# A change to a kernel

A Trainium2 kernel in raw Bass for eight cores. Each change is traced through the code before it is run; then its result is given, and at the end why.

## The inputs

From the reference program:

~~~python
D_MODEL = 1024
BATCH = 1
SEQ = 16384
DEPTH = 1
HEAD_DIM = 64
ATTN_GROUPS = ((128, 1), (512, 4), (2048, 16))
HEADS_PER_GROUP = 4
N_ATTN_HEADS = HEADS_PER_GROUP * len(ATTN_GROUPS)
ATTN_WIDTH = N_ATTN_HEADS * HEAD_DIM
ATTN_OUT_WIDTH = HEADS_PER_GROUP * HEAD_DIM
POOL_WINDOWS = (2, 4, 8, 16)
POOL_GROUP_WIDTH = D_MODEL // 16
POOL_WIDTH = POOL_GROUP_WIDTH * len(POOL_WINDOWS)
N_BRANCHES = 2
IN_WIDTH = 3 * ATTN_WIDTH + POOL_WIDTH + N_BRANCHES * D_MODEL
FFN_HIDDEN = -(-8 * D_MODEL // (3 * 256)) * 256
ROPE_THETA = 10000.0
EPS = 1e-6
NEG_INF = -1e30
kernel_name = "hybrid_dilated_attn_pool_gated_swiglu"
def setup_inputs(seed: int = 0) -> dict:
    key = jax.random.key(seed)
    ks = jax.random.split(key, 13)
    f32 = jnp.float32
    def w(k, shape, fan_in):
        return jax.random.normal(k, shape, f32) * (fan_in ** -0.5)
    def gain(k, n):
        return 1.0 + 0.1 * jax.random.normal(k, (DEPTH, n), f32)
    return {
        "x": jax.random.normal(ks[0], (BATCH, SEQ, D_MODEL), f32),
        "g_pre_mix": gain(ks[1], D_MODEL),
        "w_in": w(ks[2], (DEPTH, D_MODEL, IN_WIDTH), D_MODEL),
        "w_pool_mix": w(ks[3], (DEPTH, len(POOL_WINDOWS), POOL_GROUP_WIDTH, POOL_GROUP_WIDTH), POOL_GROUP_WIDTH),
        "pool_scale": gain(ks[4], POOL_WIDTH),
        "w_proj_attn": w(ks[5], (DEPTH, ATTN_OUT_WIDTH, D_MODEL), ATTN_OUT_WIDTH),
        "w_proj_pool": w(ks[6], (DEPTH, POOL_WIDTH, D_MODEL), POOL_WIDTH),
        "w_out": w(ks[7], (DEPTH, D_MODEL, D_MODEL), D_MODEL),
        "g_post_mix": gain(ks[8], D_MODEL),
        "g_pre_ffn": gain(ks[9], D_MODEL),
        "w_gate_up": w(ks[10], (DEPTH, D_MODEL, 2 * FFN_HIDDEN), D_MODEL),
        "w_down": w(ks[11], (DEPTH, FFN_HIDDEN, D_MODEL), FFN_HIDDEN),
        "g_post_ffn": gain(ks[12], D_MODEL),
    }
~~~

## The kernel

This version passes the check below. Parts that the changes do not touch are left out, as marked.

~~~python
import numpy as np
import concourse.bass as bass
import concourse.mybir as mybir
from concourse.bass_utils import run_bass_kernel_spmd
F32 = mybir.dt.float32
BF16 = mybir.dt.bfloat16
AF = mybir.ActivationFunctionType
ALU = mybir.AluOpType
NCORES = 8
S = 16384
D = 1024
T = S // NCORES
NT = T // 128
HT = 2048
# ... lines 15 to 17 left out
KB = 1024
# ... lines 19 to 24 left out
class Eng:
# ... lines 26 to 32 left out
    def wait(self, *evs):
        for ev in evs:
            if ev is None:
                continue
            if isinstance(ev, (list, tuple)):
                self.wait(*ev)
                continue
            key = id(ev.sem)
            if self.seen.get(key, 0) >= ev.val:
                continue
            self.seen[key] = ev.val
            sem, val = ev.sem, ev.val
            self.meta.append(("wait", id(sem), val))
            self.ops.append(lambda e, sem=sem, val=val: e.wait_ge(sem, val))
    def op(self, fn, waits=(), signal=True):
        self.wait(*waits)
        if signal:
            self.count += 1
            sem, val = self.sem, self.count
            self.meta.append(("inc", id(sem), 1))
            self.ops.append(lambda e, fn=fn, sem=sem: fn(e).then_inc(sem, 1))
            return Ev(sem, val)
        self.ops.append(lambda e, fn=fn: fn(e))
        return None
    def last(self):
        return Ev(self.sem, self.count) if self.count else None
    def dma(self, out, in_, dsem, waits=(), **kw):
        self.wait(*waits)
        dsem.count += 16
        sem = dsem.sem
        self.meta.append(("inc", id(sem), 16))
        self.ops.append(lambda e, out=out, in_=in_, sem=sem, kw=kw: e.dma_start(out=out, in_=in_, **kw).then_inc(sem, 16))
        return Ev(sem, dsem.count)
# ... lines 66 to 69 left out
class Prog:
# ... lines 71 to 76 left out
        self.sp = Eng("sync")
# ... lines 78 to 88 left out
    def dsem(self, name):
        return DSem(self.new_sem(name))
    def sb(self, name, shape, dtype, off):
        esz = 2 if dtype == BF16 else 4
        n = 1
        for s_ in shape[1:]:
            n *= s_
        assert off % 32 == 0, (name, off)
        assert off + n * esz <= ARENA_BYTES, (name, off, n * esz)
        self.nsb += 1
        return self.nc.alloc_sbuf_tensor_at("%s_%d" % (name, self.nsb), list(shape), dtype, offset=ARENA_BASE + off)
    def barrier(self):
        evs = [e.last() for e in self.cengs]
        for e in self.engs:
            e.wait(*evs)
    def check_deadlock(self):
# ... lines 105 to 107 left out
        while progress:
            progress = False
            for e in self.engs:
                while pos[e.name] < len(e.meta):
                    kind, sid, val = e.meta[pos[e.name]]
                    if kind == "wait":
                        if semv.get(sid, 0) >= val:
# ... lines 115 to 118 left out
                    else:
                        semv[sid] = semv.get(sid, 0) + val
# ... lines 121 to 153 left out
class Ring:
# ... lines 155 to 158 left out
    def get(self):
        k = self.i % len(self.items)
        self.i += 1
        return k, self.items[k], self.free[k]
    def release(self, k, ev):
        self.free[k] = ev
def build_program(taps=(), stop_after=None):
# ... lines 166 to 168 left out
    xh = din("xh", [HT, D])
    xo = din("xo", [T, D])
    wq_d = din("wq", [6, 128, 8, 128])
    wk_d = din("wk", [6, 128, 8, 128])
    wv_d = din("wv", [3, 128, 8, 256])
    wu_d = din("wu", [2, 128, 8, 128])
# ... lines 175 to 187 left out
    rotm_d = din("rotm", [128, 128])
# ... lines 189 to 194 left out
    P = Prog(nc)
    pe, act, dve, pool, sp = P.pe, P.act, P.dve, P.pool, P.sp
    d_tap = P.dsem("d_tap")
    def tap(name, ap):
# ... lines 199 to 204 left out
        for e_ in P.engs:
            e_.wait(evt)
# ... lines 207 to 211 left out
    pscm = nc.psum_tensor("ps", [128, 8, 512], F32)
    ps = pscm.__enter__()
    bank_free = [None] * 8
# ... lines 215 to 221 left out
    rotm = P.sb("rotm", [128, 128], BF16, take(256))
    masks = P.sb("masks", [128, 3, 512], BF16, take(3072))
    cpk = P.sb("cpk", [128, 52], F32, take(208))
    gpre, gffn, pscale, invw = cpk[:, 0:8], cpk[:, 8:16], cpk[:, 16:18], cpk[:, 18:20]
    invc = cpk[:, 20:52].rearrange("p (c t) -> p c t", c=2)
    uh = P.sb("uh", [128, 2, 16], F32, take(128))
# ... lines 228 to 232 left out
    wmixb = P.sb("wmixb", [128, 2, 128], BF16, take(512))
    assert o <= 6 * KB + 512, o
    o = 6 * KB + 512
    R_HT = take(32 * KB)
    R_K = take(35328)
    R_Q = take(24 * KB)
    R_V = take(36480)
    R_W = take(24 * KB)
    R_WS = take(8 * KB)
    R_ST = take(17 * KB)
    R_ZT = take(8 * KB)
    R_YP = take(8 * KB)
    R_PT = take(4 * KB)
    R_END = o
    assert o + 4 * KB <= ARENA_BYTES, o
    hT = P.sb("hT", [128, 8, 2048], BF16, R_HT)
    kT = [P.sb("kT0", [128, 2, 2176], BF16, R_K),
          P.sb("kT1", [128, 2, 2560], BF16, R_K + 8704),
          P.sb("kT2", [128, 2, 4096], BF16, R_K + 8704 + 10240)]
    KOFF = [1920, 1536, 0]
    qT = P.sb("qT", [128, 6, 2048], BF16, R_Q)
    R_X = R_V + 8 * KB
    v_part = [(0, 16, P.sb("vA0", [128, 16, 4, 64], BF16, R_V)), (16, 48, P.sb("vA1", [128, 32, 4, 64], BF16, R_X)),
              (48, 69, P.sb("vA2", [128, 21, 4, 64], BF16, R_X + 16512))]
    def v_blk(blk):
        for lo, hi, t in v_part:
            if lo <= blk < hi:
# ... lines 260 to 266 stand in the diff
    pool.wait(ev_ms1)
    dve.wait(ev_const)
    wqk = P.sb("wqk", [128, 12, 8, 128], BF16, R_W)
    wvr = P.sb("wvr", [128, 3, 8, 256], BF16, R_YP)
    wu_t = [P.sb("wu%d" % i, [128, 8, 128], BF16, R_WS + i * 2 * KB) for i in range(2)]
    wld_ev = {}
    wld_sem = {}
    def wload(group, out, in_, waits=()):
# ... lines 275 to 288 stand in the diff
    rstd_mode = {"act": False}
    def rstd_chain(ev_ss, col):
        if rstd_mode["act"]:
            e1 = act.op(lambda e: e.activation(out=msA[:, col:col + 1], in_=ssA[:, col:col + 1], func=AF.Sqrt, scale=1.0 / D, bias=EPS), waits=[ev_ss])
            return dve.op(lambda e: e.reciprocal(out=rsA[:, col:col + 1], in_=msA[:, col:col + 1]), waits=[e1])
        e1 = pool.op(lambda e: e.tensor_scalar(out=msA[:, col:col + 1], in0=ssA[:, col:col + 1], scalar1=1.0 / D, scalar2=EPS,
# ... lines 295 to 303 stand in the diff
    junk_st = {"i": 0, "ev": [None, None]}
    def sq_accum(in_ap, col, waits, jl=None, st=None):
        jl = junks if jl is None else jl
        st = junk_st if st is None else st
        k = st["i"] % 2
        st["i"] += 1
        ev = act.op(lambda e: e.activation(out=jl[k][:, :], in_=in_ap, func=AF.Square, accum_out=ssA[:, col:col + 1]),
# ... lines 311 to 335 stand in the diff
        jk = junk_st["i"] % 2
        junk_st["i"] += 1
# ... lines 338 to 344 stand in the diff
    def t_rc(i):
        col = xcol[i]
        xrs[i] = dve.op(lambda e: e.reciprocal(out=rsA[:, col:col + 1], in_=msA[:, col:col + 1]), waits=[xss[i]])
    def t_xs(i, on_act):
        xb, buf = x_buf(i)
        b3, col = i % 3, xcol[i]
        dst = xsb[b3][:, :].rearrange("p (a b) -> p a b", a=2)
        if on_act:
            ev = act.op(lambda e: e.activation(out=dst, in_=buf, func=AF.Copy, scale=rsA[:, col:col + 1]), waits=[xrs[i], xsb_free[b3]])
        else:
            ev = dve.op(lambda e: e.tensor_scalar(out=dst, in0=buf, scalar1=rsA[:, col:col + 1], scalar2=None, op0=ALU.mult),
                        waits=[xrs[i], xsb_free[b3]])
        xst_free[xb] = ev
        xsc[i] = ev
    def t_tr(i):
        b3 = i % 3
        k_, bank, fr = tr_ring.get()
        psb = ps[:, bank, :].bitcast(BF16).rearrange("p (k t) -> p k t", k=8)
        pe.wait(xsc[i], fr)
        for k in range(8):
# ... lines 365 to 372 stand in the diff
        bank_free[bank] = ev_ev
        hev[i] = ev_ev
    pj_ring = Ring([2, 3, 4, 5, 6, 7])
    def proj_fm(wfn, rhsfn, n, extra_waits=()):
        k_, bank, fr = pj_ring.get()
        pe.wait(fr, bank_free[bank], *extra_waits)
        ev = None
        for k in range(8):
            ev = pe.op(lambda e, k=k: e.matmul(ps[:, bank, 0:n], lhsT=wfn(k), rhs=rhsfn(k), start=(k == 0), stop=(k == 7)),
                       signal=(k == 7))
        return k_, bank, ev
    RS = R_V + 8 * KB
    cs = [[P.sb("cos%d" % i, [128, 512], F32, RS + i * 4 * KB), P.sb("sin%d" % i, [128, 512], F32, RS + i * 4 * KB + 2 * KB)] for i in range(2)]
    qb_t = [P.sb("qb%d" % i, [128, 512], BF16, RS + 8 * KB + i * KB) for i in range(2)]
    t1_t = [P.sb("t1_%d" % i, [128, 512], F32, RS + 10 * KB + i * 2 * KB) for i in range(2)]
    assert RS + 14 * KB <= R_X + 16512
    t2_t = [P.sb("t2b_%d" % i, [128, 512], F32, R_WS + 4 * KB + i * 2 * KB) for i in range(2)]
    d_cs = [P.dsem("d_cs%d" % i) for i in range(2)]
    cs_free = [None, None]
    cs_left = [0, 0]
    def load_tables(b, col0, nuse):
        assert cs_left[b] == 0
        cs_left[b] = nuse
        sp.dma(cs[b][0][:, :], cos_d[:, col0:col0 + 512], d_cs[b], waits=[cs_free[b]])
        return b, sp.dma(cs[b][1][:, :], sin_d[:, col0:col0 + 512], d_cs[b])
    DIL = (1, 4, 16)
    def q_dst(c, b):
        g = c // 2
        if g == 0:
            return qT[:, c, b * 512:(b + 1) * 512]
        n = 512 // DIL[g]
        return qT[:, c, :].rearrange("p (r L) -> p r L", r=DIL[g])[:, :, b * n:(b + 1) * n]
    def k_dst(g, pr, e0, n):
        if g == 0:
            return kT[0][:, pr, e0 - KOFF[0]:e0 - KOFF[0] + n]
        j0 = (e0 - KOFF[g]) // DIL[g]
        return kT[g][:, pr, :].rearrange("p (r L) -> p r L", r=DIL[g])[:, :, j0:j0 + n // DIL[g]]
    rope_state = {"pending": None, "u": 0, "qb_free": [None, None], "t1_free": [None, None], "t2_free": [None, None]}
    def rope_flush():
        pd = rope_state["pending"]
        rope_state["pending"] = None
        if pd is None:
            return
        (ub, n, g, bankA, kA, evA, ev_qb, csb, t0, ev_cs, dst) = pd
        kB, bankB, frB = pj_ring.get()
        ev_rot = pe.op(lambda e: e.matmul(ps[:, bankB, 0:n], lhsT=rotm[:, :], rhs=qb_t[ub][:, 0:n], start=True, stop=True),
                       waits=[ev_qb, frB, bank_free[bankB], wld_ev["rotm"]])
        rope_state["qb_free"][ub] = ev_rot
        ev_t1 = dve.op(lambda e: e.tensor_tensor(out=t1_t[ub][:, 0:n], in0=ps[:, bankA, 0:n], in1=cs[csb][0][:, t0:t0 + n], op=ALU.mult),
                       waits=[evA, ev_qb, ev_cs, rope_state["t1_free"][ub]])
        ev_t2 = dve.op(lambda e: e.tensor_tensor(out=t2_t[ub][:, 0:n], in0=ps[:, bankB, 0:n], in1=cs[csb][1][:, t0:t0 + n], op=ALU.mult),
                       waits=[ev_rot, rope_state["t2_free"][ub]])
        pj_ring.release(kA, ev_t1)
        bank_free[bankA] = ev_t1
        pj_ring.release(kB, ev_t2)
        bank_free[bankB] = ev_t2
        cs_free[csb] = ev_t2
        cs_left[csb] -= 1
        i0, i1 = t1_t[ub][:, 0:n], t2_t[ub][:, 0:n]
        if g:
            i0, i1 = (t.rearrange("p (j r) -> p r j", r=DIL[g]) for t in (i0, i1))
        ev_o = pool.op(lambda e: e.tensor_tensor(out=dst, in0=i0, in1=i1, op=ALU.add), waits=[ev_t1, ev_t2])
        rope_state["t1_free"][ub] = ev_o
        rope_state["t2_free"][ub] = ev_o
        rope_state["out"] = ev_o
    def rope_unit(chunk, src, n, g, tab, dst, waits, t0=0):
        u = rope_state["u"]
        rope_state["u"] += 1
        ub = u % 2
        k_, bank, ev = proj_fm(lambda k: wqk[:, chunk, k, :], lambda k: src[:, k, :], n, waits)
        ev_qb = act.op(lambda e: e.activation(out=qb_t[ub][:, 0:n], in_=ps[:, bank, 0:n], func=AF.Copy),
                       waits=[ev, rope_state["qb_free"][ub]])
        rope_flush()
        rope_state["pending"] = (ub, n, g, bank, k_, ev, ev_qb, tab[0], t0, tab[1], dst)
    def v_block(wv_tile, g, tok_ap_fn, blk, extra_waits=(), evac="act"):
        k_, bank, fr = pj_ring.get()
        pe.wait(fr, bank_free[bank], *extra_waits)
        ev = None
        for k in range(8):
            ev = pe.op(lambda e, k=k: e.matmul(ps[:, bank, 0:256], lhsT=tok_ap_fn(k), rhs=wv_tile[:, g, k, :], start=(k == 0), stop=(k == 7)),
                       signal=(k == 7))
        src = ps[:, bank, 0:256].rearrange("p (h d) -> p h d", h=4)
        if evac == "act":
            ev2 = act.op(lambda e: e.activation(out=v_blk(blk), in_=src, func=AF.Copy), waits=[ev])
        else:
            ev2 = dve.op(lambda e: e.tensor_copy(out=v_blk(blk), in_=src), waits=[ev])
        pj_ring.release(k_, ev2)
        bank_free[bank] = ev2
        return ev2
    def blk_idx(g, s_, m):
        if g == 0:
            return 48 if m == 0 else m - 1
# ... lines 465 to 559 stand in the diff
        pj_ring.release(k_, ev2)
        bank_free[bank] = ev2
    ev_hTh = pe.last()
    pool.wait(ev_hTh)
# ... lines 564 to 572 stand in the diff
    def u_unit(c, b):
        k_, bank, ev = proj_fm(lambda k: wu_t[c][:, k, :], lambda k: hT[:, k, b * 512:(b + 1) * 512], 512)
        ev2 = act.op(lambda e: e.activation(out=Xc[c][:, 16 + b * 512:16 + (b + 1) * 512], in_=ps[:, bank, 0:512], func=AF.Copy),
                     waits=[ev])
        pj_ring.release(k_, ev2)
        bank_free[bank] = ev2
        ev_X[c].append(ev2)
    wload("masks", masks[:, :, :], masks_d[:, :, :])
# ... lines 581 to 613 stand in the diff
        st = {}
        def y1():
            st[0] = eng.op(lambda e: e.tensor_tensor(out=Y[:, 1:LH], in0=X[:, t0 + 1:t0 + LH], in1=X[:, t0:t0 + LH - 1], op=ALU.add),
                           waits=ev_X[c] + [ev_z0 if c else None, ev_wz[c]])
        def z1():
            p0 = 0 if c else 64
            st[1] = eng.op(lambda e: e.tensor_tensor(out=Z[p0:128, 3:LH], in0=Y[p0:128, 3:LH], in1=Y[p0:128, 1:LH - 2], op=ALU.add), waits=[st[0]])
        def y2():
            st[2] = eng.op(lambda e: e.tensor_tensor(out=Y[:, 7:LH], in0=Z[:, 7:LH], in1=Z[:, 3:LH - 4], op=ALU.add), waits=[st[1]])
        def z2():
            st[3] = eng.op(lambda e: e.tensor_tensor(out=Z[64:128, 15:LH], in0=Y[64:128, 15:LH], in1=Y[64:128, 7:LH - 8], op=ALU.add), waits=[st[2]])
        def mean(p0):
            S = Z if p0 else Y
            p1 = p0 + 64
            ev = dve.op(lambda e: e.scalar_tensor_tensor(out=zT[p0:p1, c, t0:t0 + 1024], in0=S[p0:p1, 16:LH], scalar=invw[p0:p1, c:c + 1],
                                                         in1=X[p0:p1, t0 + 16:t0 + LH], op0=ALU.mult, op1=ALU.subtract), waits=[st[n - 1]])
            if hh == 0:
                ev = dve.op(lambda e: e.tensor_tensor(out=S[p0:p1, 16:32], in0=S[p0:p1, 16:32], in1=invc[p0:p1, c, :], op=ALU.mult), waits=[ev])
                ev = dve.op(lambda e: e.tensor_tensor(out=zT[p0:p1, c, 0:16], in0=S[p0:p1, 16:32], in1=X[p0:p1, 16:32], op=ALU.subtract), waits=[ev])
            ev_wz[c] = ev
# ... lines 634 to 639 stand in the diff
        elif g == 1:
            cols = slice(512 * (m - 1) + s_, 512 * m, 4)
# ... lines 642 to 655 stand in the diff
    def pt_slot(u):
        return u % 3 if u < 18 or u % 3 < 2 else 3
    s_ring = Ring([(0, 1), (2, 3)])
    o_ring = Ring([4, 5])
    pj_ring = Ring([6, 7])
    dve.wait(wld_ev["masks"])
    def kcol(g, s_, slot, prev):
        m = 0 if prev else 1
        if g == 0:
            kb = 4 * s_ + slot + m
            return slice(kb * 128, (kb + 1) * 128), blk_idx(0, 0, kb)
        if g == 1:
            return slice(s_ * 640 + 128 * (slot + m), s_ * 640 + 128 * (slot + m + 1)), blk_idx(1, s_, slot + m)
        r = 4 * s_ + slot
        return slice(r * 256 + 128 * m, r * 256 + 128 * (m + 1)), blk_idx(2, r, m)
    def att_scores(u):
        g, s_, half, pr = units[u]
        ks, (b0, b1), frS = s_ring.get()
        pe.wait(frS, bank_free[b0], bank_free[b1], rope_ev[2 * g + pr], rope_ev[6 + 2 * g + pr])
        for sl in range(2):
            slot = 2 * half + sl
            qs = slice((4 * s_ + slot) * 128, (4 * s_ + slot + 1) * 128)
            for prev in range(2):
                kc, _ = kcol(g, s_, slot, prev)
# ... lines 680 to 685 left out
        ev_e = act.op(lambda e: e.activation(out=PT[k3][:, :, :], in_=ps[:, b0:b0 + 2, :], func=AF.Exp, scale=0.125), waits=[ev, pt_free[k3]])
        s_ring.release(ks, ev_e)
        bank_free[b0] = ev_e
        bank_free[b1] = ev_e
# ... lines 690 to 692 left out
    def att_apply(u):
        g, s_, half, pr = units[u]
        k3 = pt_slot(u)
        ko, bank, frO = o_ring.get()
        pe.wait(frO, bank_free[bank], att_ev[u])
# ... lines 698 to 711 left out
        src = ps[:, bank, :].rearrange("p (n t) -> p n t", n=2)
        if g == 0:
            t0 = s_ * 512 + half * 256
            dst = acc[:, :, pr, t0:t0 + 256]
        elif g == 1:
            dst = acc[:, :, pr, s_ + 1024 * half:1024 * (half + 1):4]
        else:
            src = ps[:, bank, :].rearrange("p (n r a) -> p n r a", n=2, r=2)
            r0 = 4 * s_ + 2 * half
            dst = acc[:, :, pr, :].rearrange("p n (a r) -> p n r a", r=16)[:, :, r0:r0 + 2, :]
        if g == 0:
            ev2 = act.op(lambda e: e.activation(out=dst, in_=src, func=AF.Copy), waits=[ev])
            acc0[0] = ev2
        else:
            ev2 = dve.op(lambda e: e.tensor_tensor(out=dst, in0=src, in1=dst, op=ALU.add), waits=[ev, acc0[0]])
            acc_ev[pr] = ev2
        o_ring.release(ko, ev2)
        bank_free[bank] = ev2
    units = [(g, s_, half, pr) for g in range(2) for s_ in range(4) for half in range(2) for pr in range(2)]
    units += [(2, s_, half, pr) for pr in range(2) for s_ in range(4) for half in range(2)]
    att_ev = {}
    acc0 = [None]
    acc_ev = {}
    oT2 = P.sb("oT2", [128, 2, 2048], BF16, R_Q + 16 * KB)
    ev_oT = {}
    def att_norm(pr, b, eng):
        tok = slice(b * 512, (b + 1) * 512)
        ev_ln = act.op(lambda e: e.activation(out=acc[:, 1, pr, tok], in_=acc[:, 1, pr, tok], func=AF.Ln), waits=[acc_ev[pr]])
        ev_ex = act.op(lambda e: e.activation(out=acc[:, 1, pr, tok], in_=acc[:, 1, pr, tok], func=AF.Exp, scale=-1.0), waits=[ev_ln])
        ev_oT[(pr, b)] = eng.op(lambda e: e.tensor_tensor(out=oT2[:, pr, tok], in0=acc[:, 0, pr, tok], in1=acc[:, 1, pr, tok], op=ALU.mult),
                                waits=[ev_ex, acc_ev[pr], qk_done[pr]])
    wpa = P.sb("wpa", [128, 2, D], BF16, R_YP + 4 * KB)
    wpp = P.sb("wpp", [128, 2, D], BF16, R_PT)
    wgs = [P.sb("wgs%d" % i, [128, 2, 8, 128], BF16, R_ST + 8 * KB + i * 4 * KB) for i in range(2)]
# ... lines 746 to 754 stand in the diff
    for u in range(-1, len(units) + 2):
        if 0 <= u < len(units):
            att_scores(u)
            if u in (39, 47):
                qk_done[u // 40] = pe.last()
# ... lines 760 to 782 stand in the diff
            napp += 1
        if u == 37:
            assert nv == len(v_list)
            ev_v = pe.last()
            wg_ev = [pool.dma(wgs[i][:, :, :, :], wg_d[i], d_wg[i], waits=[ev_wz[1]]) for i in range(2)]
            pool.dma(wpa[:, :, :], wpa_d[:, :, :], d_wm2, waits=[ev_v])
            ev_wp = pool.dma(wpp[:, :, :], wpp_d[:, :, :], d_wm2)
        if u >= 41 and u % 2 == 1 and u < 48:
            att_norm(0, (u - 41) // 2, pool)
    for b in range(4):
        att_norm(1, b, dve if b % 2 == 0 else pool)
    tap("hT", hT[:, :, :])
    tap("qT", qT[:, :, :])
    tap("acc", acc[:, :, :, :])
    tap("ypool", ypool[:, :, :])
    if stop_after == "attn":
# ... lines 799 to 802 left out
    m1 = [P.sb("m1_%d" % i, [128, 512], F32, R_ST + i * 2 * KB) for i in range(2)]
    m2 = [P.sb("m2_%d" % i, [128, 512], F32, R_ST + 4 * KB + i * 2 * KB) for i in range(2)]
    wout = P.sb("wout", [128, 8, D], BF16, R_W)
    gpost = P.sb("gpost", [128, D], F32, R_W + 16 * KB)
    wg_free = [None, None]
    d_wo = P.dsem("d_wo")
# ... lines 809 to 813 left out
    for c in range(8):
        wb = c % 2
        ev_wg = wg_ev[c]
        if 1 <= c < 7:
            wg_ev.append(pool.dma(wgs[(c + 1) % 2][:, :, :, :], wg_d[c + 1], d_wg[(c + 1) % 2], waits=[wg_free[(c + 1) % 2]]))
        if c == 1:
            pool.wait(*ev_oT.values())
            for k in range(8):
                ev_wo = pool.dma(wout[:, k, :], wout_d[:, k, :], d_wo)
            ev_gp = sp.dma(gpost[:, :], gpost_d[:, :], P.dsem("d_gpost"), waits=list(ev_oT.values()))
        for b in range(4):
# ... lines 825 to 828 left out
            pe.wait(frm, bank_free[b1], bank_free[b2], bank_free[b3], bank_free[b4], ev_wg, ev_wp, ev_yp)
# ... lines 830 to 835 left out
            for p_ in range(2):
                pe.wait(ev_oT[(p_, b)])
# ... lines 838 to 844 left out
            ea = act.op(lambda e, ub=ub, b1=b1: e.activation(out=sga[ub][:, :], in_=ps[:, b1, :], func=AF.Sigmoid), waits=[e1, sg_free[ub]])
            eb = act.op(lambda e, ub=ub, b2=b2: e.activation(out=sgp[ub][:, :], in_=ps[:, b2, :], func=AF.Sigmoid), waits=[e2])
            em1 = dve.op(lambda e, ub=ub, b3=b3: e.tensor_tensor(out=m1[ub][:, :], in0=ps[:, b3, :], in1=sga[ub][:, :], op=ALU.mult), waits=[ea, e3, m_free[ub]])
            em2 = dve.op(lambda e, ub=ub, b4=b4: e.tensor_tensor(out=m2[ub][:, :], in0=ps[:, b4, :], in1=sgp[ub][:, :], op=ALU.mult), waits=[eb, e4])
# ... lines 849 to 869 left out
    d_xi = [P.dsem("d_xi%d" % i) for i in range(4)]
    d_x1o = [P.dsem("d_x1o%d" % i) for i in range(3)]
# ... lines 872 to 881 left out
    def wout_stage1(i):
        b = i % 4
        ev_x = sp.dma(xin[b][:, :], xo[i * 128:(i + 1) * 128, :], d_xi[b], waits=[xin_free[b]] + ev_merge)
        kp, pr_, frp = pair_ring.get()
        pe.wait(frp, bank_free[pr_[0]], bank_free[pr_[1]], ev_wo, ev_mT[i // 4])
        ev = None
# ... lines 888 to 913 left out
        bank_free[pr_[0]] = ev_t
        bank_free[pr_[1]] = ev_t
        return (i, b, ev_t, ev_x)
    def wout_stage2add(st):
        (i, b, ev_t, ev_x) = st
        xb = i % 3
        ev_o = add_part(ev_t, xin[b], ev_x, x1b[xb], x1b_free[xb], i % 3)
        xin_free[b] = ev_o
        ev_st = sp.dma(x1s_d[i * 128:(i + 1) * 128, :], x1b[xb][:, :], d_x1o[xb], waits=[ev_o])
# ... lines 923 to 931 left out
    def wout_stage2b2(st):
# ... lines 933 to 937 left out
        k_, bank, fr = tr_ring2.get()
        psb = ps[:, bank, :].bitcast(BF16).rearrange("p (k t) -> p k t", k=8)
        pe.wait(ev_xs, fr, bank_free[bank])
# ... lines 941 to 947 left out
        bank_free[bank] = ev_ev
        h2_ev[i] = ev_ev
    wgu_boot = [P.sb("wgub%d" % i, [128, 2, 8, 128], BF16, R_Q + i * 4 * KB) for i in range(2)]
    d_gub = [P.dsem("d_gub%d" % i) for i in range(2)]
    boot_ev = [pool.dma(wgu_boot[i][:, :, :, :], wgu_d[i], d_gub[i]) for i in range(2)]
    d_wd = P.dsem("d_wd")
    ev_gf = sp.dma(gfin[:, :], gfin_d[:, :], P.dsem("d_gfin"))
# ... lines 955 to 975 left out
    d_gu = [P.dsem("d_gu%d" % i) for i in range(3)]
    gu_free = [None, None, None]
    sa_free = [None, None]
    d_x1i = [P.dsem("d_x1i%d" % i) for i in range(2)]
    d_out = [P.dsem("d_out%d" % i) for i in range(2)]
# ... lines 981 to 988 left out
    def issue_gu(idx):
        hf, j = loads[idx]
        b = idx % 3
        ld_ev[idx] = pool.dma(wgu[b][:, :, :, :], wgu_d[j], d_gu[b], waits=[gu_free[b], ev_wout])
# ... lines 993 to 995 left out
    for hf in range(2):
        for j in range(NJ):
# ... lines 998 to 1004 left out
            for b in range(2):
# ... lines 1006 to 1009 left out
                pe.wait(fra, bank_free[ba], bank_free[bb], ld_ev[idx], [h2_ev[8 * hf + 4 * b + t] for t in range(4)])
# ... lines 1011 to 1018 left out
                es = act.op(lambda e, ub=ub, ba=ba: e.activation(out=sa[ub][:, :], in_=ps[:, ba, :], func=AF.Silu), waits=[e1, sa_free[ub]])
# ... lines 1020 to 1030 left out
        for il in range(8):
            i = hf * 8 + il
            b = i % 2
            ev_x1 = sp.dma(xin[b][:, :], x1s_d[i * 128:(i + 1) * 128, :], d_x1i[b], waits=[xin_free[b], x1_store_ev[i]])
            kp, pr_, frp = pair_ring2.get()
            pe.wait(frp, bank_free[pr_[0]], bank_free[pr_[1]], ev_wd, ev_ff)
# ... lines 1037 to 1049 left out
            ev_out = sp.dma(out_d[i * 128:(i + 1) * 128, :], obuf[b][:, :], d_out[b], waits=[ev_o])
# ... lines 1051 to 1073 left out
def _host_inputs(x, g_pre_mix, w_in, w_pool_mix, pool_scale, w_proj_attn, w_proj_pool, w_out,
# ... lines 1075 to 1078 left out
    def chunks(wcols, n):
        nc_ = wcols.shape[1] // n
        return np.ascontiguousarray(wcols.reshape(8, 128, nc_, n).transpose(2, 1, 0, 3))
    wq = chunks(w_in[:, 0:768], 128)
    wk = chunks(w_in[:, 768:1536], 128)
    wv = chunks(w_in[:, 1536:2304], 256)
    wu = chunks(w_in[:, 2304:2560], 128)
# ... lines 1086 to 1088 left out
    wmix = np.ascontiguousarray(np.asarray(w_pool_mix, f)[0])
# ... lines 1090 to 1103 left out
    pscale = np.ascontiguousarray(np.asarray(pool_scale, f)[0].reshape(2, 128).T)
# ... lines 1105 to 1109 left out
    rotm = np.zeros((128, 128), f)
# ... lines 1111 to 1120 left out
    for c in range(NCORES):
        mH = mP if c > 0 else np.zeros_like(mP)
        masks = np.stack([np.concatenate([mC, mC, m0, m1], axis=1) for m0, m1 in ((mP, mP), (mH, mP), (mH, mH))], axis=1)
        xo = x[c * T:(c + 1) * T]
# ... lines 1125 to 1129 left out
        m.update(xh=np.ascontiguousarray(xh_), xo=np.ascontiguousarray(xo), masks=masks, cpk=np.concatenate([gpre, gffn, pscale, invw, invc.reshape(128, 32)], axis=1),
                 cost=np.ascontiguousarray(C[:, c * T:c * T + HT + T]), sint=np.ascontiguousarray(Sn[:, c * T:c * T + HT + T]))
# ... lines 1132 to 1141 left out
~~~

## The check

Each version is built for the chip and then run in the instruction-level simulator with its race detector on. The run must end, and the outputs must be finite and agree with the reference within bounds. A version can fail by a data race, a semaphore race, a deadlock, NaN or inf, wrong values, a read of memory that it has not written, or a refusal by the build. The simulator fills memory that was never written with NaN and refuses most reads of bytes that still belong to an earlier tile.

## Change 1, to the kernel above

~~~diff
--- before.py
+++ after.py
@@ -260,7 +260,6 @@
                 return t[:, blk - lo, :, :]
     d_c = P.dsem("d_const")
     ev_const = act.dma(cpk[:, :], cpk_d[:, :], d_c)
-    act.wait(ev_const)
     ev_ms1 = dve.op(lambda e: e.memset(nhalf[:, :], -0.5))
     ev_ms3 = dve.op(lambda e: e.memset(onesb[:, :], 1.0))
     ev_ms4 = dve.op(lambda e: e.memset(wmixb[:, :, :], 0.0))
@@ -275,14 +274,10 @@
         if group not in wld_sem:
             wld_sem[group] = P.dsem("d_w_" + group)
         wld_ev[group] = pool.dma(out, in_, wld_sem[group], waits=list(waits))
-    def load_wk(g):
-        for c in (6 + 2 * g, 7 + 2 * g):
-            wload("wk%d" % g, wqk[:, c, :, :], wk_d[c - 6])
+    def load_chunk(c):
+        wload("c%d" % c, wqk[:, c, :, :], wk_d[c - 6] if c >= 6 else wq_d[c])
     def load_wv(g):
         wload("wv%d" % g, wvr[:, g, :, :], wv_d[g])
-    def load_wq(g):
-        for c in (2 * g, 2 * g + 1):
-            wload("wq%d" % g, wqk[:, c, :, :], wq_d[c])
     wload("ident", ident[:, :], ident_d[:, :])
     pe.wait(wld_ev["ident"])
     ss_col = [0]
@@ -295,9 +290,7 @@
                                                op0=ALU.mult, op1=ALU.add), waits=[ev_ss])
         e2 = pool.op(lambda e: e.tensor_tensor(out=rsA[:, col:col + 1], in0=msA[:, col:col + 1], in1=nhalf[:, :], op=ALU.pow), waits=[e1])
         return e2
-    NXB = 10
     xst = [P.sb("xst%d" % i, [128, D], F32, (R_ST + i * 4 * KB) if i < 2 else (R_ZT + (i - 2) * 4 * KB)) for i in range(4)]
-    xst += [P.sb("xst%d" % (4 + i), [128, D], F32, R_HT + i * 4 * KB) for i in range(NXB - 4)]
     xsb = [P.sb("xsb%d" % i, [128, D], BF16, R_ST + 8 * KB + i * 2 * KB) for i in range(2)]
     xsb.append(P.sb("xsb2", [128, D], BF16, R_END))
     junks = [P.sb("junk%d" % i, [128, D], BF16, R_ST + 12 * KB + i * 2 * KB) for i in range(2)]
@@ -311,25 +304,28 @@
                     waits=list(waits) + [st["ev"][k]])
         st["ev"][k] = ev
         return ev
-    d_x = [P.dsem("d_x%d" % i) for i in range(NXB + 4)]
-    xst_free = [None] * (NXB + 4)
+    NXO = 8
+    xse = [P.sb("xse%d" % i, [128, D], F32, R_Q + i * 4 * KB) for i in range(NXO)]
+    d_x = [P.dsem("d_x%d" % i) for i in range(NXO + 8)]
+    xst_free = [None] * (NXO + 8)
     xsb_free = [None, None, None]
     tr_ring = Ring([0, 1])
     hTh = P.sb("hTh", [128, 8, 2048], BF16, R_Q)
-    NTH = HT // 128
-    hTf = P.sb("hTf", [128, 8, 1024], F32, R_HT)
+    hThf = P.sb("hThf", [128, 8, 1024], F32, R_Q)
     xld, xcol, xss, xrs, xsc, hev = {}, {}, {}, {}, {}, {}
     def x_buf(i):
-        n = i - NTH
-        if n < 0:
-            return i % NXB, xst[i % NXB][:, :].rearrange("p (a b) -> p a b", a=2)
-        if 4 <= n < 8:
-            return NXB + n - 4, hTf[:, 2 * (n - 4):2 * (n - 4) + 2, 512:1024]
+        n = i % NT
+        if i < NT and n >= 4:
+            j = (n - 4) % NXO
+            return 4 + j, xse[j][:, :].rearrange("p (a b) -> p a b", a=2)
+        if i >= NT and 4 <= n < 8:
+            return 4 + NXO + n - 4, hThf[:, 2 * (n - 4):2 * (n - 4) + 2, 512:1024]
         return n % 4, xst[n % 4][:, :].rearrange("p (a b) -> p a b", a=2)
     def x_load(i):
         xb, buf = x_buf(i)
-        src = xh[i * 128:(i + 1) * 128, :] if i < NTH else xo[(i - NTH) * 128:(i - NTH + 1) * 128, :]
-        xld[i] = sp.dma(buf, src.rearrange("p (a b) -> p a b", a=2), d_x[xb], waits=[xst_free[xb]])
+        src = xo[i * 128:(i + 1) * 128, :] if i < NT else xh[(i - NT) * 128:(i - NT + 1) * 128, :]
+        ew = [xsc[t] for t in range(8, NT)] if i >= NT and buf is not None and 4 <= i - NT < 8 else []
+        xld[i] = sp.dma(buf, src.rearrange("p (a b) -> p a b", a=2), d_x[xb], waits=[xst_free[xb]] + ew)
     def t_sq(i):
         col = xcol[i] = ss_col[0] % 48
         ss_col[0] += 1
@@ -338,7 +334,7 @@
         ev = act.op(lambda e: e.activation(out=junks[jk][:, :].rearrange("p (a b) -> p a b", a=2), in_=x_buf(i)[1], func=AF.Square,
                                            accum_out=ssA[:, col:col + 1]), waits=[xld[i], junk_st["ev"][jk]])
         junk_st["ev"][jk] = ev
-        if i < NTH:
+        if i < 8:
             xrs[i] = rstd_chain(ev, col)
         else:
             xss[i] = act.op(lambda e: e.activation(out=msA[:, col:col + 1], in_=ssA[:, col:col + 1], func=AF.Sqrt, scale=1.0 / D, bias=EPS), waits=[ev])
@@ -365,8 +361,8 @@
             ev_tr = pe.op(lambda e, k=k: e.transpose(out=psb[:, k, :], in_=xsb[b3][:, k * 128:(k + 1) * 128], identity=ident[:, :]),
                           signal=(k == 7))
         xsb_free[b3] = ev_tr
-        dst, c0 = (hTh, i * 128) if i < NTH else (hT, (i - NTH) * 128)
-        ew = [xsc[t] for t in (range(6, NTH) if i < NTH + 8 else range(NTH + 4, NTH + 8))] if i >= NTH else []
+        dst, c0 = (hT, i * 128) if i < NT else (hTh, (i - NT) * 128)
+        ew = [xsc[t] for t in (range(8, NT) if i < NT + 8 else range(NT + 4, NT + 8))] if i >= NT else []
         ev_ev = dve.op(lambda e: e.tensor_tensor(out=dst[:, :, c0:c0 + 128], in0=psb,
                                                  in1=gpre[:, :].unsqueeze(2).to_broadcast([128, 8, 128]), op=ALU.mult), waits=[ev_tr] + ew)
         tr_ring.release(k_, ev_ev)
@@ -465,95 +461,86 @@
         if g == 1:
             return 49 + s_ if m == 0 else 16 + 4 * s_ + (m - 1)
         return 53 + s_ if m == 0 else 32 + s_
-    def k_halo(tab, g, e0, n, t0=0):
-        return [lambda pr=pr: rope_unit(6 + 2 * g + pr, hTh[:, :, e0:e0 + n], n, g, tab, k_dst(g, pr, e0, n),
-                                        [wld_ev["wk%d" % g], [hev[t] for t in range(e0 // 128, (e0 + n) // 128)]], t0) for pr in range(2)]
     def v_halo(g, r, evac):
         v_block(wvr, g, lambda k: hTh[:, k, KOFF[g] + r:2048:DIL[g]], blk_idx(g, r, 0), extra_waits=[wld_ev["wv%d" % g]], evac=evac)
+    tab_seq = [(HT + b * 512, 6) for b in range(4)] + [(0, 2), (512, 2), (1024, 2), (1536, 6)] + [(HT + b * 512, 6) for b in range(4)]
+    tabs = []
+    def next_tables():
+        if len(tabs) < len(tab_seq):
+            tabs.append(load_tables(len(tabs) % 2, *tab_seq[len(tabs)]))
+    work = []
+    def add_k(seq, chunks, b, t0=0, n=512, avail=0):
+        for j, c in enumerate(chunks):
+            g = c // 2 % 3
+            own_b = seq < 4
+            src = hT[:, :, b * 512:(b + 1) * 512] if own_b else hTh[:, :, b * 512 + t0:b * 512 + t0 + n]
+            e0 = HT + b * 512 if own_b else b * 512 + t0
+            tiles = [(0 if own_b else NT) + (b * 512 + t0) // 128 + t for t in range(n // 128)]
+            def f(c=c, g=g, src=src, e0=e0, tiles=tiles, first=(j == 0 and t0 == 0 and c in (6, 10))):
+                rope_unit(c, src, n, g, tabs[seq], k_dst(g, c % 2, e0, n), [wld_ev["c%d" % c], [hev[t] for t in tiles]], t0)
+                if first and seq:
+                    next_tables()
+            work.append((avail, f))
+    for b in range(4):
+        add_k(b, (6, 10, 7, 11, 8, 9), b, avail=4 * b + 7)
+    for b in range(4):
+        add_k(4 + b, (10, 11), b, avail=NT + 4 * b + 7)
+    add_k(7, (8, 9), 3, avail=NT + 19)
+    add_k(7, (6, 7), 3, t0=384, n=128, avail=NT + 19)
     for i in range(4):
         x_load(i)
-    tab_h = [load_tables(0, 0, 2)]
-    for i in range(4, NXB):
+    next_tables()
+    for i in range(4, 8):
         x_load(i)
-    tab_h.append(load_tables(1, 512, 2))
-    wplan = {0: [lambda: load_wk(2)], 1: [lambda: wload("rotm", rotm[:, :], rotm_d[:, :])], 4: [lambda: load_wv(2)],
-             8: [lambda: load_wk(1)], 10: [lambda: load_wk(0)], 12: [lambda: load_wv(1)], 14: [lambda: load_wv(0)],
-             16: [lambda: load_wq(0)], 17: [lambda: load_wq(2)], 18: [lambda: load_wq(1)]}
-    k2 = []
-    for s_ in range(NTH + 3):
-        if s_ < NTH:
-            t_sq(s_)
-        for f in wplan.get(s_, ()):
-            f()
-        if 0 <= s_ - 3:
-            t_tr(s_ - 3)
-            if s_ >= 7 and s_ % 4 == 3:
-                k2 = k_halo(tab_h[s_ // 4 - 1], 2, 512 * (s_ // 4 - 1), 512)
-            if k2:
-                k2.pop(0)()
-            elif s_ >= 9 and s_ % 4 == 1:
-                rope_flush()
-                if s_ == 9:
-                    tab_h.append(load_tables(0, 1024, 2))
-                if s_ == 13:
-                    tab_h.append(load_tables(1, 1536, 6))
-        i = s_ - 2
-        if 0 <= i < NTH:
-            t_xs(i, i % 3 == 0)
-            if i + NXB < NTH:
-                x_load(i + NXB)
-            if 10 <= i < 14:
-                x_load(NTH + i - 10)
-    xst_free[NXB:] = [[xsc[t] for t in range(6, NTH)]] * 4
-    for n in range(4, 8):
-        x_load(NTH + n)
-    k2 = k_halo(tab_h[3], 2, 1536, 512)
-    k1 = k_halo(tab_h[3], 1, 1536, 512)
-    k0 = k_halo(tab_h[3], 0, 1920, 128, 384)
-    own = NTH
-    own_k = [0]
-    def own_tick():
-        k = own_k[0]
-        own_k[0] += 1
-        if 0 <= k - 1 < NT:
-            t_rc(own + k - 1)
-        if 0 <= k - 3 < NT:
-            t_tr(own + k - 3)
-        if 0 <= k - 2 < NT:
+    next_tables()
+    for i in range(8, 12):
+        x_load(i)
+    wplan = {0: (6, 10, 7, 11, 8, 9), 8: "wv2", 12: "wv1", 16: "wv0", 18: (0,), 19: (4,), 20: (1,), 21: (5,), 22: (2,), 23: (3,), 24: "wu"}
+    NTICK = 2 * NT + 3
+    credit = 0
+    for k in range(NTICK):
+        for c in wplan.get(k, ()) if not isinstance(wplan.get(k), str) else ():
+            load_chunk(c)
+            if c == 6:
+                wload("rotm", rotm[:, :], rotm_d[:, :])
+        if isinstance(wplan.get(k), str):
+            if wplan[k] == "wu":
+                for c in range(2):
+                    wload("wu", wu_t[c][:, :, :], wu_d[c])
+            else:
+                load_wv(int(wplan[k][2]))
+        if 0 <= k - 1 < 2 * NT and k - 1 in xss:
+            t_rc(k - 1)
+        if 0 <= k - 3:
+            t_tr(k - 3)
+        if 0 <= k - 2 < 2 * NT:
             n = k - 2
-            t_xs(own + n, True)
-            if n < 4:
-                x_load(own + n + 8)
+            t_xs(n, n % 4 != 3 if n >= 4 else n % 2 == 0)
+            if 4 <= n < 8 or 16 <= n < 20 or 24 <= n < 28:
+                x_load(n + (8 if n < 20 else 4))
             elif 8 <= n < 12:
-                x_load(own + n + 4)
-        if k < NT:
-            t_sq(own + k)
-    k2[0]()
-    own_tick()
-    k2[1]()
+                x_load(n + 8)
+            elif n == 15:
+                for m in range(20, 24):
+                    x_load(m)
+        if k < 2 * NT:
+            t_sq(k)
+        if k >= 7:
+            credit += 5
+        while credit >= 4 and work and work[0][0] <= k:
+            credit -= 4
+            work.pop(0)[1]()
+        credit = min(credit, 8)
+    while work:
+        work.pop(0)[1]()
+    rope_flush()
+    assert len(tabs) == 9
     for r in range(16):
-        v_halo(2, r, "dve")
-        if r == 1:
-            rope_flush()
-            tab_own = load_tables(0, HT, 12)
-        if r % 3 == 2:
-            own_tick()
-        if r == 5:
-            for c in range(2):
-                wload("wu", wu_t[c][:, :, :], wu_d[c])
-    k1[0]()
-    own_tick()
-    k1[1]()
+        v_halo(2, r, "dve" if r % 2 else "act")
+    next_tables()
     for r in range(4):
-        v_halo(1, r, "dve")
-        if r == 1:
-            rope_flush()
-    own_tick()
-    for f in k0:
-        f()
+        v_halo(1, r, "dve" if r % 2 else "act")
     v_halo(0, 0, "dve")
-    own_tick()
-    rope_flush()
     for c in range(2):
         k_, bank, ev = proj_fm(lambda k, c=c: wu_t[c][:, k, :], lambda k: hTh[:, k, 2032:2048], 16, [wld_ev["wu"]])
         ev2 = dve.op(lambda e, c=c, bank=bank: e.tensor_copy(out=uh[:, c, :], in_=ps[:, bank, 0:16]), waits=[ev])
@@ -564,9 +551,9 @@
     L = 2064
     LH = 1040
     Xc = [P.sb("X0", [128, L], F32, R_ST + 8256), P.sb("X1", [128, L], F32, R_ST)]
-    Yc = [P.sb("Y0", [128, LH], F32, R_X + 8 * KB), P.sb("Y1", [128, LH], F32, R_ST + 8256)]
-    Zc = [P.sb("Z0", [128, LH], F32, R_X + 8 * KB + 4160), P.sb("Z1", [128, LH], F32, R_ST + 8256 + 4160)]
-    assert R_ST + 8256 + 8320 <= R_ZT and R_X + 8 * KB + 8320 <= R_X + 16512
+    Yc = [P.sb("Y0", [128, LH], F32, R_W + 12 * KB), P.sb("Y1", [128, LH], F32, R_ST + 8256)]
+    Zc = [P.sb("Z0", [128, LH], F32, R_W + 12 * KB + 4160), P.sb("Z1", [128, LH], F32, R_ST + 8256 + 4160)]
+    assert R_ST + 8256 + 8320 <= R_ZT and 12 * KB + 8320 <= 24 * KB
     zT = P.sb("zT", [128, 2, 2048], BF16, R_ZT)
     ypool = zT
     ev_X = [[], []]
@@ -581,33 +568,6 @@
     for g in range(4):
         c, hf = g // 2, g % 2
         wload("wmix", wmixb[64 * hf:64 * hf + 64, c, 64 * hf:64 * hf + 64], wmix_d[g, :, :], waits=[ev_ms4])
-    rope_ev = {}
-    for b in range(4):
-        tab = tab_own
-        order = (6, 10, 7, 11, 8, 9, 0, 4, 1, 5, 2, 3) if b < 3 else (6, 0, 7, 1, 10, 8, 11, 9, 4, 5, 2, 3)
-        for n, c in enumerate(order):
-            g = c // 2 % 3
-            dst = q_dst(c, b) if c < 6 else k_dst(g, c % 2, HT + b * 512, 512)
-            rope_unit(c, hT[:, :, b * 512:(b + 1) * 512], 512, g, tab, dst,
-                      [wld_ev["w%s%d" % ("q" if c < 6 else "k", g)], [hev[own + 4 * b + t] for t in range(4)]])
-            rope_ev[order[n - 1]] = rope_state["out"]
-            if n == 0 and b < 3:
-                tab_own = load_tables((b + 1) % 2, HT + (b + 1) * 512, 12)
-            if b < 2 and n % 2 == 1 and n < 10:
-                own_tick()
-            if b == 1 and n == 11:
-                act.wait(pe.last())
-                dve.wait(pe.last(), act.last())
-                for c2 in range(2):
-                    ev_X[c2].append(dve.op(lambda e, c2=c2: e.tensor_copy(out=Xc[c2][:, 0:16], in_=uh[:, c2, :])))
-            if b > 1 and n % 3 == 2:
-                u_unit(b - 2, n // 3)
-    assert own_k[0] == NT + 3
-    rope_flush()
-    rope_ev[order[-1]] = rope_state["out"]
-    ev_qk = pe.last()
-    act.wait(ev_qk, dve.last(), pool.last())
-    dve.wait(ev_qk, pool.last())
     def window_half(eng, c, hh):
         Y, Z, X, t0 = Yc[c], Zc[c], Xc[c], 1024 * hh
         n = 4 if c else 2
@@ -634,6 +594,43 @@
         return [y1, z1, y2, z2][:n], [lambda: mean(0), lambda: mean(64)]
     ev_z0 = []
     ev_wz = [None, None]
+    def pool_mix(c, b):
+        k_, bank, fr = pj_ring.get()
+        ev = pe.op(lambda e: e.matmul(ps[:, bank, 0:512], lhsT=wmixb[:, c, :], rhs=zT[:, c, b * 512:(b + 1) * 512], start=True, stop=True),
+                   waits=[fr, bank_free[bank], wld_ev["wmix"], ev_wz[c]])
+        ev2 = act.op(lambda e: e.activation(out=ypool[:, c, b * 512:(b + 1) * 512], in_=ps[:, bank, 0:512], func=AF.Copy,
+                                            scale=pscale[:, c:c + 1]), waits=[ev])
+        pj_ring.release(k_, ev2)
+        bank_free[bank] = ev2
+    rope_ev = {c: rope_state["out"] for c in range(6, 12)}
+    act.wait(pe.last(), dve.last(), ev_const)
+    dve.wait(pe.last(), act.last(), dve.last())
+    for c in range(2):
+        ev_X[c].append(dve.op(lambda e, c=c: e.tensor_copy(out=Xc[c][:, 0:16], in_=uh[:, c, :])))
+    for b in range(4):
+        u_unit(0, b)
+    h00, h01 = window_half(dve, 0, 0), window_half(dve, 0, 1)
+    c0_steps = h00[0] + h00[1] + h01[0] + h01[1]
+    order = (0, 4, 1, 5, 2, 3)
+    for q in range(24):
+        b, c = q // 6, order[q % 6]
+        rope_unit(c, hT[:, :, b * 512:(b + 1) * 512], 512, c // 2, tabs[8 + b], q_dst(c, b), [wld_ev["c%d" % c]])
+        if q:
+            rope_ev[order[(q - 1) % 6]] = rope_state["out"]
+        if q and q % 6 == 0:
+            next_tables()
+        if q in (1, 3, 5, 7):
+            u_unit(1, q // 2)
+        if 6 <= q < 14:
+            c0_steps[q - 6]()
+        if 18 <= q < 22:
+            pool_mix(0, q - 18)
+    rope_flush()
+    rope_ev[order[-1]] = rope_state["out"]
+    ev_z0.append(ev_wz[0])
+    ev_qk = pe.last()
+    act.wait(ev_qk, dve.last(), pool.last())
+    dve.wait(ev_qk, pool.last())
     def v_own(g, s_, m, evac="act"):
         if g == 0:
             cols = slice((m - 1) * 128, m * 128)
@@ -642,14 +639,6 @@
         else:
             cols = slice(s_, 2048, 16)
         v_block(wvr, g, lambda k: hT[:, k, cols], blk_idx(g, s_, m), evac=evac)
-    def pool_mix(c, b):
-        k_, bank, fr = pj_ring.get()
-        ev = pe.op(lambda e: e.matmul(ps[:, bank, 0:512], lhsT=wmixb[:, c, :], rhs=zT[:, c, b * 512:(b + 1) * 512], start=True, stop=True),
-                   waits=[fr, bank_free[bank], wld_ev["wmix"], ev_wz[c]])
-        ev2 = act.op(lambda e: e.activation(out=ypool[:, c, b * 512:(b + 1) * 512], in_=ps[:, bank, 0:512], func=AF.Copy,
-                                            scale=pscale[:, c:c + 1]), waits=[ev])
-        pj_ring.release(k_, ev2)
-        bank_free[bank] = ev2
     acc = P.sb("acc", [128, 2, 2, 2048], F32, R_W)
     PT = [P.sb("PT%d" % i, [128, 2, 512], BF16, off) for i, off in enumerate((R_END, R_END + 2 * KB, R_X + 6 * KB, R_YP))]
     pt_free = [None] * 4
@@ -746,9 +735,9 @@
     d_wm2 = P.dsem("d_wm2")
     d_wg = [P.dsem("d_wg%d" % i) for i in range(2)]
     qk_done = {}
-    h00, h01 = window_half(dve, 0, 0), window_half(dve, 0, 1)
     h10, h11 = window_half(pool, 1, 0), window_half(pool, 1, 1)
-    c0_steps = h00[0] + h00[1] + h01[0] + h01[1]
+    for f in h10[0]:
+        f()
     v_list = [(0, 0, 1 + n) for n in range(16)] + [(1, n // 4, 1 + n % 4) for n in range(16)] + [(2, n, 1) for n in range(16)]
     nv = 0
     napp = 0
@@ -760,23 +749,15 @@
         while nv < min(len(v_list), 6 * (u + 4) // 5):
             v_own(*v_list[nv])
             nv += 1
-        if 0 <= u < 8:
-            c0_steps[u]()
-            if u == 7:
-                ev_z0.append(dve.last())
-                for f in h10[0]:
-                    f()
-        if 9 <= u < 13:
-            pool_mix(0, u - 9)
-        if u in (13, 14):
-            h10[1][u - 13]()
-            if u == 14:
+        if u in (7, 8):
+            h10[1][u - 7]()
+            if u == 8:
                 for f in h11[0]:
                     f()
-        if u in (20, 21):
-            h11[1][u - 20]()
-        if 22 <= u < 26:
-            pool_mix(1, u - 22)
+        if u in (14, 15):
+            h11[1][u - 14]()
+        if 17 <= u < 21:
+            pool_mix(1, u - 17)
             ev_yp = act.last()
         if napp <= u - 2:
             att_apply(napp)
~~~

### Trace

1. The diff, hunk by hunk.
- ACT's early wait on `ev_const` is dropped. Weight loads become one semaphore per chunk, `c0`..`c11`.
- `xst` shrinks to 4 buffers. New `xse` (8 x 4 KiB at `R_Q`) and `hThf` (32 KiB at `R_Q`) are added, with 16 `d_x` semaphores.
- `t_sq` takes the Pool chain for i<8 only. `t_tr` now puts tiles 0..15 into `hT` and 16..31 into `hTh`.
- A tick loop of 35 with a `work` list replaces the halo-first schedule. Tables go through `tab_seq`, and the V halo evacuates on ACT and DVE in turn.
- Y0/Z0 move to `R_W + 12 * KB`.
- The K/Q loop becomes a Q-only loop of 24 units, with window steps and `pool_mix(0, ..)` inside. `pool_mix` is defined earlier.
- The attention loop shifts its c=1 window work to u = 7, 8, 14, 15, 17..20.

2. ACT without `act.wait(ev_const)`: does it read `cpk` early? ACT now does Square, Sqrt, Copy with `scale=rsA`, and plain Copy. `gpre` is read by DVE, after `dve.wait(ev_const)`. The first ACT read of `cpk` is `scale=pscale[...]` in `pool_mix`, which follows `act.wait(pe.last(), dve.last(), ev_const)`. That line closes it. `bias=EPS` is not a `cpk` column.

3. X loads. The initial calls cover 0..11. Then n=4..7 loads 12..15, n=8..11 loads 16..19, n=15 loads 20..23, n=16..19 loads 24..27 and n=24..27 loads 28..31, so every tile is loaded once. Buffers:
- Tile 4 takes j=0, xb=4. Tile 12 also takes j=0 and waits for `xst_free[4]` = xsc[4], just set by `t_xs(4)`.
- Tile 16 takes `xst[0]` after xsc[0], tile 24 after xsc[16], and tile 28 after xsc[24].
- Tiles 20..23 take xb 12..15, the last of the 16.

No `d_x` semaphore carries two DMAs in flight, since each reuse waits for the reader of the former load.

4. The overlay at `R_Q`. `hTh` rows are 4 KiB, and `hThf[:, k, 512:1024]` is bytes 2048..4095 of row k, the tokens 1024..2047. Loads 20..23 write there, over all eight `xse` buffers. Their `ew` is xsc[8..15], which exists because the call follows `t_xs(15)`. Tiles 8..11 are the last users of j=4..7 and 12..15 of j=0..3, so all eight are covered. The Square reads precede xsc through the rstd chain.

Evacuations 16..23 write tokens 0..1023 and wait for xsc[8..15]. `t_tr(16)` is at tick 19 and xsc[15] is set at tick 17. Evacuations 24..31 write the upper half and wait for xsc[20..23]; `t_tr(24)` is at tick 27, and xsc[23] is set at tick 25. The overlay is ordered in both directions.

5. Does `hTh` reach anything live? `R_Q` is 24 KiB, so `hTh` ends at `R_V + 8 * KB` = `RS`. Tables, qb and t1 begin exactly there. `kT` ends at `R_Q`, and `hT` has no overlay any more. V halo blocks 48..68 lie in vA2, above `R_X + 16512`. There is no overlap.

6. rstd. For i=8, `t_sq` at tick 8 sets xss, `t_rc(8)` runs at tick 9, and `t_xs(8)` runs at tick 10. For i=7 the Pool chain sets xrs at tick 7 and `t_xs(7)` runs at tick 9; `7 in xss` is false. The last tick, 34, runs `t_tr(31)`.

7. Work and `hev`. Own b needs tiles 4b..4b+3. Tile 4b+3 is evacuated at tick 4b+6 and `avail` is 4b+7. Halo b=3 has avail 35, past the last tick 34, so it runs in `while work`, when hev[31] exists. The g=0 unit has t0=384, n=128, tile 16+15=31, e0=1920 and destination columns 0..127 of `kT[0]`. For g=1, e0=1536 gives j0=0 and own b=0 gives j0=128. These indices are right.

8. Tables: can `assert cs_left[b] == 0` fire? tabs 0 and 1 are loaded first. The first unit of seq 1 flushes the sixth use of seq 0, then loads tabs[2] into buffer 0 with count 0. At seq 4, six uses of seq 3 are flushed, and tabs[5] goes to buffer 1. Seq 7 loads tabs[8] after both uses of seq 6. Its six uses are 10, 11, 8, 9, 6, 7, and `first` is false for c=8 and for t0=384. The length is 9 as asserted. tabs[9] follows the final flush. In the Q loop q=6 loads tabs[10], q=12 loads tabs[11], and at q=18 the list is full. `cs_free` orders each overwrite. The asserts hold.

9. PSUM ring with a pending unit. Could the ring wrap onto an unreleased bank? In the Q loop a unit's projection bank is followed by at most the previous unit's rotation bank, one `u_unit` or `pool_mix`, one projection and one rotation bank before release: five of six. V halo starts after `rope_flush()`. No wrap occurs.

10. Weights. Each `c%d` is waited for by its own unit. Q chunks load at ticks 18..23. `wv2`, `wv1` and `wv0` load at 8, 12 and 16 into a fresh `R_YP`. `wu` loads at 24 and is waited for by the uh matmul. `rotm` loads at tick 0. `u_unit` has no `hev` wait, but PE already waited for hev[0..15] in the K units.

11. qT over `hTh`: Pool writes it after `pool.wait(ev_hTh)`, and `ev_hTh` follows the last halo read.

12. Y0/Z0 cover `R_W` 12288..20608, that is wqk chunks 6..10. DVE first writes there at q=6, after `dve.wait(pe.last(), ...)`, which includes every K matmul. Q uses chunks 0..5, in bytes 0..12287. `acc` later overlays all of it. ACT writes it after `act.wait(ev_qk, dve.last(), pool.last())`, and the eight c0 steps ended at q=13.

13. X tiles over xst, xsb and junk. `u_unit(0, b)` on ACT follows waits for PE and DVE. PE's last transpose waited for xsc[31], which follows the Square of tile 31, so junk and `xst` are finished. DVE's copy of `uh` waits for PE, ACT and DVE. `zT` over xst[2], xst[3] has the same order. `u_unit(1, q // 2)` gives b = 0, 1, 2, 3 for q = 1, 3, 5, 7.

14. c0 window and mix. `ev_X[0]` has five events before q=6. `pool_mix(0, ..)` at q=18..21 waits for `ev_wz[0]` and `wmix`, loaded above.

15. c=1 window. Y1/Z1 lie over X0. Pool's `y1` waits for `ev_z0`, filled with `ev_wz[0]` before `h10[0]` runs, and for all of `ev_X[1]`. Means run at u=7, 8. `h11[0]` then waits for `ev_wz[1]`. Means follow at 14, 15 and the mix at 17..20. The `wgs` load at u=37 waits for `ev_wz[1]`.

16. `rope_ev`. K entries all take the last K output on Pool. Q entries end with the q=18..23 values, and `order[-1]` after the flush. ACT-evacuated V halo blocks precede every attention Exp on the same in-order ACT queue, and each `att_ev` that PE awaits comes after its Exp.

17. Deadlock: every wait names an event already issued when it is traced, so no cycle can form. The new semaphores are about eight, and the printed ones stay below the 256 on the core, of which some are reserved. Whether left-out lines use `NTH` or the removed `xst` entries is not shown.

18. Weighing: no fault was found. The riskiest new access is the DMA of halo tiles 20..23 into `hThf` over the `xse` buffers, closed by `ew = [xsc[t] for t in range(8, NT)]` issued at n==15. The forecast is a pass.

Verdict before the run: it passes the check (chance of passing: 88 in 100).

### Result

The version passed the check. It also gave the right result on a Trainium2 chip.

## Why change 1 passed

A near version failed with a data race:

~~~text
RaceCondition: Single-core race (core 0)
READ(uh_5_47) without proper synchronization with prior op WRITE(uh_5_47) which is DVE instruction #152, but this READ is only synchronized with DVE instructions through #148.
Prior Instruction I-7743 : DVE TensorCopy out=[dt.float32@uh_5_47_set:[[32, 128], [1, 16]]] in=[dt.float32@ps_set+2560:[[4096, 128], [1, 16]]]  update:S[p_vector]++1
Current Instruction I-7747 : DVE TensorCopy out=[dt.float32@X0_53_95_set:[[2064, 128], [1, 16]]] in=[dt.float32@uh_5_47_set:[[32, 128], [1, 16]]]  update:S[p_vector]++1
~~~

From that version to this one:

~~~diff
--- before.py
+++ after.py
@@ -605,5 +605,5 @@
     rope_ev = {c: rope_state["out"] for c in range(6, 12)}
     act.wait(pe.last(), dve.last(), ev_const)
-    dve.wait(pe.last(), act.last())
+    dve.wait(pe.last(), act.last(), dve.last())
     for c in range(2):
         ev_X[c].append(dve.op(lambda e, c=c: e.tensor_copy(out=Xc[c][:, 0:16], in_=uh[:, c, :])))
~~~

The place that could most easily have broken is the handover of `uh`. DVE writes it from PSUM with `tensor_copy(out=uh[:, c, :], ...)` and then, with no other DVE instruction between the two pairs, reads it into `Xc[c][:, 0:16]`.

In the old order those reads stood inside the Q/K loop at b == 1. PE projections that waited for the freed banks, and DVE waits on PE, lay between, so DVE was likely ordered behind its own write that way.

Here `pe.last()` is the matmul before the second copy (c=1), and PE had waited for neither copy. `act.last()` is an ACT event issued earlier, since `act.wait(... dve.last() ...)` adds no ACT instruction that signals. Only `dve.last()` in `dve.wait(pe.last(), act.last(), dve.last())` covers the copies.

The near version lacks exactly that argument. Its message names the pair: I-7743 writes `uh` as DVE #152, I-7747 reads it into X0, synchronized only through #148.

The rule comes from the message and from the Trainium skill's VectorE page: the DRAIN does not make a same-engine read after write safe. The page also measured that one intervening DVE op removes the stale read. One copy stands between each write and its read here, so harm on the chip from the near version is not established, and no chip run of it is shown.

The trace in hindsight. The forecast was right. Step 13 touches the deciding place: "DVE's copy of `uh` waits for PE, ACT and DVE". It uses this only to free the X tiles and never asks who last wrote `uh` or whether the PE and ACT waits alone would do. Step 18 names the `hThf` load as the riskiest access instead; its `ew` reasoning holds on recount. The result settles the doubt of step 17 about left-out lines for the build and this run; its deadlock reasoning agrees with the run.

To carry over. When a reordering brings a DVE read close behind the DVE write of the same buffer, check that some wait covers that write's own event; waits on PE or ACT events issued before the write do not.
